# A change to a kernel

A Trainium2 kernel in Tile. Each change is traced through the code before it is run; then its result is given, and at the end why.

## The inputs

From the reference program:

~~~python
D_MODEL = 1024
BATCH = 1
SEQ = 512
DEPTH = 1
CTX_LEN = 256
GRID_W = 64
EPS = 1e-6
HG_HEADS = 4
HG_DK = 128
HG_DV = 128
HG_KDIM = HG_HEADS * HG_DK
HG_WIDTH = HG_HEADS * HG_DV
CHUNK = 32
HY_WIDTH = 512
HY_SHORT = 3
HY_EMB = 33
HY_FILTER_HIDDEN = 64
HY_FILTER_SCALE = 0.05
HY_DECAY_TARGET = 1e-2
HY_FAST_PCT = 0.3
HY_SLOW_PCT = 1.5
SPLIT_POINTS = (HG_KDIM, 2 * HG_KDIM, 3 * HG_KDIM, 3 * HG_KDIM + HG_WIDTH,
                3 * HG_KDIM + 2 * HG_WIDTH, 3 * HG_KDIM + 2 * HG_WIDTH + 3 * HY_WIDTH)
IN_WIDTH = 3 * HG_KDIM + 2 * HG_WIDTH + 3 * HY_WIDTH + 2 * D_MODEL
N_GROUPS = 4
EXPERTS_PER_GROUP = 8
TOP_K = 2
D_EXPERT = 512
kernel_name = "hybrid_hgrn2_hyena_hmoe_dit_block"
F32 = jnp.float32
~~~

The reference program's inputs, by name, type and shape:

~~~text
x: float32 [1, 512, 1024]
c: float32 [1, 1024]
ctx: float32 [1, 256, 1024]
c_ctx: float32 [1024]
ada_w: float32 [1, 1024, 6144]
ada_b: float32 [1, 6144]
norm1_g: float32 [1, 1024]
norm2_g: float32 [1, 1024]
w_in: float32 [1, 1024, 6144]
hgrn_lb: float32 [2, 2, 512]
hgrn_norm_g: float32 [1, 128]
hy_conv_w: float32 [1, 3, 1536]
hy_conv_b: float32 [1, 1536]
hy_filt_w1: float32 [1, 33, 64]
hy_filt_b1: float32 [1, 64]
hy_filt_freq1: float32 [1, 64]
hy_filt_w2: float32 [1, 64, 64]
hy_filt_b2: float32 [1, 64]
hy_filt_freq2: float32 [1, 64]
hy_filt_w3: float32 [1, 64, 1024]
hy_d: float32 [1, 512]
w_proj_a: float32 [1, 512, 1024]
w_proj_b: float32 [1, 512, 1024]
w_out: float32 [1, 1024, 1024]
moe_router_g_w: float32 [1, 1024, 4]
moe_router_g_b: float32 [1, 4]
moe_router_e_w: float32 [1, 4, 1024, 8]
moe_router_e_b: float32 [1, 4, 8]
moe_w_gate: float32 [1, 4, 8, 1024, 512]
moe_w_up: float32 [1, 4, 8, 1024, 512]
moe_w_down: float32 [1, 4, 8, 512, 1024]
final_norm_g: float32 [1024]
~~~

## The kernel

This version passes the check below. Parts that the changes do not touch are left out, as marked.

~~~python
import math
from contextlib import ExitStack
import concourse.bass as bass
import concourse.tile as tile
from concourse import mybir
from concourse.bass import ds
from concourse._compat import with_exitstack
F32 = mybir.dt.float32
F32R = mybir.dt.float32r
BF = mybir.dt.bfloat16
I32 = mybir.dt.int32
AF = mybir.ActivationFunctionType
OP = mybir.AluOpType
AX = mybir.AxisListType
P = 128
T = 512
NT = 4
TC = 256
D = 1024
KD = 8
H = 4
EPS = 1e-6
NE = 32
CAP = 64
NEXTRA = 15
NA = 19
# ... lines 27 to 33 stand in the diff
MAGIC = 12582912.0
C_ID, C_MF, C_MB, C_ONE, C_TRI, C_TOK, C_I8, C_I32, C_HALF, C_N = 0, 128, 256, 384, 512, 640, 644, 652, 684, 686
@with_exitstack
def kernel_body(ctx: ExitStack, tc: tile.TileContext, a, out, dbg=None):
    nc = tc.nc
    V, G = nc.vector, nc.gpsimd
    dbg = dbg or {}
    PSUM = bass.MemoryType.PSUM
    NOSYNC = mybir.DependencyInfo(mybir.DependencyClass.NoSync, mybir.DependencyReason.DATA)
    def dump(name, tile_ap, idx=None):
        if name in dbg:
            dst = dbg[name] if idx is None else dbg[name][idx]
            nc.sync.dma_start(dst, tile_ap)
    const = ctx.enter_context(tc.tile_pool(name="const", bufs=1))
    dram = ctx.enter_context(tc.tile_pool(name="dram", bufs=1, space=bass.MemoryType.DRAM))
    pp = ctx.enter_context(tc.tile_pool(name="pp", bufs=1, space=PSUM))
    base = ctx.enter_context(tc.tile_pool(name="base", bufs=1))
    mid = ctx.enter_context(tc.tile_pool(name="mid", bufs=1))
    front = ExitStack()
    fp = front.enter_context(tc.tile_pool(name="front", bufs=1))
    def ps_mm(shape=(P, 512)):
        return pp.tile(list(shape), F32, name="ps_mm", tag="mm", bufs=4)
    def ps_t(shape=(P, 512)):
        return pp.tile(list(shape), F32, name="ps_t", tag="t", bufs=4)
    def th(name, shape=(P, 512), dt=F32):
        return fp.tile(list(shape), dt, name=name, tag="h", bufs=NB)
    def tj(name, shape=(P, 512), dt=F32):
        return fp.tile(list(shape), dt, name=name, tag="j", bufs=NJ)
    def ta(name, shape=(P, 2, 512), dt=F32):
        return mid.tile(list(shape), dt, name=name, tag="a", bufs=NA)
    def unit(name, shape, dt=F32):
        return base.tile(list(shape), dt, name=name, tag="w8", bufs=NU)
    gate, users = [None], []
    def act(o, i, f, **kw):
        r = nc.scalar.activation(o, i, f, **kw)
        if f not in (AF.Copy, AF.Identity, AF.Square):
            users.append(r)
            if gate[0] is not None:
                tc.add_manual_dep(r.ins, gate[0].ins.name, NOSYNC, reason="activation table")
        return r
# ... lines 74 to 80 left out
    def mm(o, l, r, start=True, stop=True):
        nc.tensor.matmul(o, l, r, start=start, stop=stop)
# ... lines 83 to 86 left out
    def split(view, shape):
        hi = fp.tile(list(shape), F32R, name="wh", tag="wh", bufs=2)
        lo = fp.tile(list(shape), F32R, name="wl", tag="wl", bufs=2)
        act(hi, view, AF.Copy)
        V.tensor_sub(lo, view, hi)
        return hi, lo
    zT = th("zT")
    nc.sync.dma_start(zT[0:33], a["k_z"])
    cst = const.tile([P, C_N], F32, name="cst")
    nc.sync.dma_start(cst, a["k_cst"])
    ident = cst[:, C_ID:C_ID + P]
    maskf = cst[:, C_MF:C_MF + P]
    maskb = cst[:, C_MB:C_MB + P]
    ones_m = cst[:, C_ONE:C_ONE + P]
    fw = const.tile([P, 2, 64], F32, name="fw")
    nc.scalar.dma_start(fw[0:33, 0], a["hy_filt_w1"][0])
    nc.scalar.dma_start(fw[0:64, 1], a["hy_filt_w2"][0])
    cT = const.tile([P, 2, KD], F32, name="cT")
    nc.scalar.dma_start(cT[:, 0, :], a["c"][0].rearrange("(p k) -> p k", k=KD))
    nc.scalar.dma_start(cT[:, 1, :], a["c_ctx"].rearrange("(p k) -> p k", k=KD))
    eps_t = const.tile([P, 1], F32, name="eps_t")
    V.memset(eps_t, EPS)
# ... lines 109 to 120 left out
    rowp = ta("rowp")
    nc.scalar.dma_start(rowp[0:8], a["k_row"])
    G.dma_start(prow[73:81], a["norm1_g"][0].rearrange("(k p) -> k p", p=P))
    G.dma_start(prow[81:97], a["ada_b"][0, 0:2 * D].rearrange("(k p) -> k p", p=P))
    prm = const.tile([P, P], F32, name="prm")
    pt = ps_t((P, P))
    nc.tensor.transpose(pt, prow, ident)
# ... lines 128 to 135 left out
    xs_d = dram.tile([T, D], F32, name="xs_d")
    mrow_d = dram.tile([4, D], F32, name="mrow_d")
    xts = []
    for i in range(NT):
        x = ta("x", (P, D))
        nc.sync.dma_start(x, a["x"][0, i * P:(i + 1) * P, :])
        xts.append(x)
# ... lines 143 to 150 left out
    ada_v = a["ada_w"][0].rearrange("(p k) n -> p k n", k=KD)
    w_in_v = a["w_in"][0].rearrange("(k p) n -> p k n", p=P)
    def ada_rows(c0, ks, p):
        for k in ks:
            aw = unit("aw", (P, 2048))
            nc.sync.dma_start(aw, ada_v[:, k, c0:c0 + 2048])
            for j in range(4):
                mm(p[32 * j:32 * j + 32], ccs[:, k, :], aw[:, j * 512:(j + 1) * 512], k == 0, k == KD - 1)
    def columns2(c0, c1):
        w = unit("wi", (P, 2, KD, P))
        nc.sync.dma_start(w[:, 0], w_in_v[:, :, c0:c0 + P])
        nc.sync.dma_start(w[:, 1], w_in_v[:, :, c1:c1 + P])
        return w[:, 0], w[:, 1]
    def columns(c0):
        w = unit("wi", (P, KD, 256))
        nc.sync.dma_start(w, w_in_v[:, :, c0:c0 + 256])
        return w[:, :, 0:P], w[:, :, P:2 * P]
    ccs = const.tile([P, KD, 32], F32, name="ccs")
    V.memset(ccs, 0.0)
    act_set(SILU)
    for j in range(2):
        act(ccs[:, :, j], cT[:, j, :], AF.Silu)
    def sin_layer(ps, b, f, nm):
        x = th(nm + "a")[0:64]
        V.tensor_scalar(x, ps, prm[0:64, 69 + b:70 + b], prm[0:64, 69 + f:70 + f], op0=OP.add, op1=OP.mult)
        n = th(nm + "n")[0:64]
        V.tensor_scalar(n, x, 1.0 / (2.0 * math.pi), MAGIC, op0=OP.mult, op1=OP.add)
        V.tensor_scalar(n, n, MAGIC, None, op0=OP.subtract)
        V.scalar_tensor_tensor(x, n, -TWO_PI_HI, x, op0=OP.mult, op1=OP.add)
        V.scalar_tensor_tensor(x, n, -TWO_PI_LO, x, op0=OP.mult, op1=OP.add)
        V.tensor_scalar(x, x, 3.1415925, -3.1415925, op0=OP.min, op1=OP.max)
        s = th(nm + "s")[0:64]
        act(s, x, AF.Sin)
        return s
    pz = ps_t()
    mm(pz[0:64], fw[0:33, 0], zT[0:33])
    h1 = sin_layer(pz[0:64], 0, 1, "f1")
    pz = ps_t()
# ... lines 189 to 191 left out
    def rstd_of(x, nm, junk, n=D):
        ss = const.tile([P, 1], F32, name=nm + "s", tag="st", bufs=8)
        act(junk, x, AF.Square, accum_out=ss)
        act(ss, ss, AF.Ln, scale=1.0 / n, bias=eps_t)
        r = const.tile([P, 1], F32, name=nm + "r", tag="st", bufs=8)
        act(r, ss, AF.Exp, scale=-0.5)
        return r
    xn = []
    for i, x in enumerate(xts):
        p = ps_t()
# ... lines 202 to 204 left out
        xn.append(ta("xn", (P, D)))
        r = rstd_of(x, "x", th("junk", (P, D), BF))
        V.tensor_scalar(xn[i], x, r, None, op0=OP.mult)
    pada = ps_mm()
    ada_rows(0, range(KD), pada)
# ... lines 210 to 212 left out
    for m in range(4):
        f = th(f"hf{m}")
        b = th(f"hb{m}")
        for j, dst in ((0, f), (1, b)):
            ph = ps_t()
# ... lines 218 to 224 left out
        hp.append(s)
        hm.append(b)
    def dft(b, srcs_c, srcs_s, new):
        r = []
        for cs, src in ((0, srcs_c), (2, srcs_s)):
            p2 = []
            for par in range(2):
                p = ps_t()
# ... lines 233 to 252 left out
    for kk in range(4):
# ... lines 254 to 262 left out
    hT = [ta("hT", dt=F32R) for k in range(KD)]
# ... lines 264 to 271 left out
    def proj(w, with_ctx=False):
        hi, lo = split(w, (P, KD, P))
# ... lines 274 to 283 left out
        act(u, p, AF.Identity, scale=cw(1, n), bias=cb(n))
# ... lines 285 to 295 left out
        for kk in range(KD // 2):
# ... lines 297 to 327 left out
    Y = []
    for b in range(2):
# ... lines 330 to 332 left out
        for re, s, kr, ks in ((re0, s0, kr0, ks0), (re1, s1, kr1, ks1)):
# ... lines 334 to 343 left out
        A, B, C, Dd = (th(f"Y{n}{b}") for n in range(4))
# ... lines 345 to 358 left out
    for j in range(4):
# ... lines 360 to 372 left out
        hl = ta("yb", dt=F32R)
# ... lines 374 to 395 left out
    Z, ZC, VB, VC, Q, S = {}, {}, {}, {}, {}, {}
# ... lines 397 to 471 left out
    def gla(d, h, lf):
        kk, q = Z[d, h], Q[h]
# ... lines 474 to 482 left out
        V.tensor_sub(r16(Qp), c16, c16[:, :, mid:mid + 1].to_broadcast([P, 16, 32]))
        Ke = th("Ke")
        V.tensor_sub(r16(Ke), c16[:, :, end:end + 1].to_broadcast([P, 16, 32]), c16)
        E = const.tile([P, 4, 4], F32, name="E", tag="E", bufs=2)
        act(E, c[:, end::32].rearrange("p (b l) -> p b l", l=4), AF.Exp)
        Kp = th("Kp")
        act(Kp, Qp, AF.Exp, scale=-1.0)
        act(Qp, Qp, AF.Exp)
        act(Ke, Ke, AF.Exp)
        Qe = c
        act(Qe, c, AF.Exp)
        V.tensor_mul(Qp, Qp, q)
        V.scalar_tensor_tensor(Kp, kk, oml(d, h), Kp, op0=OP.mult, op1=OP.mult)
        V.tensor_mul(Qe, Qe, q)
        V.scalar_tensor_tensor(Ke, kk, oml(d, h), Ke, op0=OP.mult, op1=OP.mult)
        F = const.tile([P, 4, 16], F32, name="F", tag="F", bufs=2)
# ... lines 499 to 519 left out
        G.tensor_mul(r4(KU), r4(Ke), dn[:, :, :, None].to_broadcast([P, 4, 4, 32]))
        Za = th("Za")[:, 0:384].rearrange("p (b l c) -> p b l c", l=3, c=32)
        sa = slice(1, 4) if d == 0 else slice(0, 3)
        G.tensor_mul(Za, r4(Qe)[:, :, sa], fa[:, :, :, None].to_broadcast([P, 4, 3, 32]))
        Zb = th("Zb")[:, 0:256].rearrange("p (b l c) -> p b l c", l=2, c=32)
        sb = slice(2, 4) if d == 0 else slice(0, 2)
        G.tensor_mul(Zb, r4(Qe)[:, :, sb], fb[:, :, :, None].to_broadcast([P, 4, 2, 32]))
        Zi = th("Zi")
        G.tensor_mul(r4(Zi), r4(Qe), up[:, :, :, None].to_broadcast([P, 4, 4, 32]))
        bs = (0, 1, 2) if d == 0 else (3, 2, 1)
        pk = ps_t((P, 3, P))
        for n, b in enumerate(bs):
            nc.tensor.transpose(pk[:, n], KU[:, b * P:(b + 1) * P], ident)
        kut = th("kut")[:, 0:384].rearrange("p (b c) -> p b c", c=P)
        act(kut, pk, AF.Copy)
        pu = ps_t((P, 3, P))
        for n, b in enumerate(bs):
            mm(pu[:, n], kut[:, n], VB[h][:, b])
        s = S[d, h]
        for n, b in enumerate(bs):
            nb = b + 1 if d == 0 else b - 1
            V.scalar_tensor_tensor(s[:, nb], s[:, b], F[:, b, 8:9], pu[:, n], op0=OP.mult, op1=OP.add)
        ps = ps_t((P, 4, P))
        for b in range(4):
            for i in range(4):
                k = slice(b * P + 32 * i, b * P + 32 * i + 32)
# ... lines 546 to 562 left out
        for i in range(4):
            pr = slice(32 * i, 32 * i + 32)
            ts = slice(32 * i, P) if d == 0 else slice(0, 32 * i + 32)
            n = ts.stop - ts.start
            m = (maskf if d == 0 else maskb)[pr, ts]
            V.tensor_mul(at[pr, :, ts], ps[pr, :, ts], m[:, None, :].to_broadcast([32, 4, n]))
        return at, Zi
    def core(h, sgc, sg):
# ... lines 571 to 574 left out
        po = ps_t()
# ... lines 576 to 583 left out
        V.tensor_scalar(ot, po, ng, None, op0=OP.mult)
        sq = th("sq")
        act(sq, po, AF.Square)
        pm = ps_t()
# ... lines 588 to 590 left out
    def readout(ot, sq):
        act(sq, sq, AF.Ln, bias=eps_t)
        act(sq, sq, AF.Exp, scale=-0.5)
# ... lines 594 to 598 left out
    for h in range(4):
        r = sig_head(h)
        if late is not None:
# ... lines 602 to 606 left out
    def branch_cols(j, c0):
        w = unit("wp", (P, 4, 512))
        nc.sync.dma_start(w, wp_v[j][:, :, c0:c0 + 512])
        return [w[:, :, i * P:(i + 1) * P] for i in range(4)]
    def branch(w, y):
        hi, lo = split(w, (P, 4, P))
        p = ps_mm()
        for k in range(4):
            mm3(p, (hi[:, k], lo[:, k]), y[k], k == 0, k == 3)
        return p
    ada = dict(n=0)
    def ada_step():
        half, k = divmod(ada["n"], KD)
        ada["n"] += 1
        c0 = 2048 + 2048 * half
        if k == 0:
            ada["acc"] = [th("acc") for j in range(4)]
        for j in range(4):
            w, acc = th("ada"), ada["acc"][j]
            nc.sync.dma_start(w, ada_v[:, k, c0 + j * 512:c0 + (j + 1) * 512])
            if k == 0:
                V.tensor_scalar(acc, w, ccs[:, k, 0:1], None, op0=OP.mult)
            else:
                V.scalar_tensor_tensor(acc, w, ccs[:, k, 0:1], acc, op0=OP.mult, op1=OP.add)
        if k == KD - 1:
            brow = th("brow")
            G.memset(brow, 0.0)
            nc.scalar.dma_start(brow[0:128:32], a["ada_b"][0, c0:c0 + 2048].rearrange("(j n) -> j n", n=512))
            p = ps_t()
# ... lines 636 to 638 left out
            V.scalar_tensor_tensor(mr, p, float(P), brow, op0=OP.mult, op1=OP.add)
            nc.scalar.dma_start(mrow_d.rearrange("m (j n) -> (m j) n", n=512)[4 * half:4 * half + 4], mr[0:128:32])
    gr = []
    for c in range(2):
        for w in columns(2048 + 256 * c):
            x = tj("g")
            act(x, proj(w), AF.Copy)
            gr.append(x)
            ada_step()
    gb, pb = [], []
    for n in range(8):
        if n % 4 == 0:
            wb = branch_cols(1, n * P)
        x = tj("pb")
        V.tensor_copy(x, branch(wb[n % 4], yb))
        pb.append(x)
        if n % 2 == 0:
            wg = columns(5120 + n * P)
        x = tj("gb")
        act(x, proj(wg[n % 2]), AF.Copy)
        gb.append(x)
        ada_step()
    O[3] = readout(*late)
    act_set(SIGM)
    ya = []
    for h in range(4):
        s = th("sgg")
        act(s, gr[h], AF.Sigmoid)
        G.tensor_mul(s, s, gr[h])
        V.tensor_mul(s, s, O[h])
        dump("y_a", s, h)
        hl = ta("ya", dt=F32R)
        act(hl[:, 0], s, AF.Copy)
        G.tensor_sub(hl[:, 1], s, hl[:, 0])
        ya.append((hl[:, 0], hl[:, 1]))
    w_out_v = a["w_out"][0].rearrange("(k p) d -> p k d", p=P)
    def out_raw(kk, hf):
        w = unit("wo", (P, 4, 512))
        nc.sync.dma_start(w, w_out_v[:, 4 * kk:4 * kk + 4, hf * 512:(hf + 1) * 512])
        return w
    def halves(hi, lo, w):
        act(hi, w, AF.Copy)
# ... lines 681 to 687 stand in the diff
            wg = columns(4096 + n * P)
        if n % 4 == 0:
            wa = branch_cols(0, n * P)
        act(gb[n], gb[n], AF.Sigmoid)
        G.tensor_mul(gb[n], gb[n], pb[n])
        e = tj("ga")
        act(e, proj(wg[n % 2]), AF.Sigmoid)
        V.tensor_mul(e, e, branch(wa[n % 4], ya))
        G.tensor_add(e, e, gb[n])
        dump("mixed", e, n)
        hl = ta("mix", dt=F32R)
        act(hl[:, 0], e, AF.Copy)
        V.tensor_sub(hl[:, 1], e, hl[:, 0])
        mix.append((hl[:, 0], hl[:, 1]))
        if n < 4:
            ada_step()
        if n in (3, 5):
            w = out_raw(n // 4, 0)
            for k in range(4):
                wo0.append(halves(th("woh", dt=F32R), th("wol", dt=F32R), w[:, k]))
    act_set(EXPLN)
    xacc = []
    for i in range(NT):
# ... lines 711 to 716 stand in the diff
            mm3(p, tuple(m[:, i * P:(i + 1) * P] for m in mix[k]), wo[k], k == 0, k == KD - 1)
# ... lines 718 to 773 stand in the diff
    post = ctx.enter_context(tc.tile_pool(name="post", bufs=1, reuse_waits="tile"))
    def pt_(name, shape, tag=None, bufs=1, dt=F32):
        return post.tile(list(shape), dt, name=name, tag=tag or name, bufs=bufs)
    def unit2(name, shape, n):
        if n < NV:
            return stream.tile(list(shape), F32, name=name, tag="va", bufs=NV)
# ... lines 780 to 791 stand in the diff
        return pt_(name, [P] + list(shape), dt=dt)
    tri_b = rt("tri_b", (P,), BF)
    V.tensor_copy(tri_b, cst[:, C_TRI:C_TRI + P])
    one_b = rt("one_b", (P,), BF)
# ... lines 796 to 801 stand in the diff
        v = rt(nm + "v", (NT, n))
        V.tensor_tensor(v, x, m[:, :, None].to_broadcast([P, NT, n]), op=OP.is_ge)
        V.scalar_tensor_tensor(v, v, -8.0, i8[:, None, 0:n].to_broadcast([P, NT, n]), op0=OP.mult, op1=OP.add)
        mi = rt(nm + "i", (NT,))
        V.tensor_reduce(mi, v, axis=AX.X, op=OP.min)
        oh = rt(nm + "o", (NT, n))
        V.tensor_tensor(oh, v, mi[:, :, None].to_broadcast([P, NT, n]), op=OP.is_equal)
# ... lines 809 to 815 stand in the diff
    oh1, m1 = first_max(el, 8, "r1")
    el2 = rt("el2", (NT, 8))
    V.scalar_tensor_tensor(el2, oh1, -1e30, el, op0=OP.mult, op1=OP.add)
# ... lines 819 to 840 stand in the diff
    V.tensor_tensor(eg, L[:, :, 0:4], gm[:, :, None].to_broadcast([P, NT, 4]), op=OP.subtract)
    act(eg, eg, AF.Exp)
    ptop = rt("ptop", (NT,))
    V.tensor_reduce(ptop, eg, axis=AX.X, op=OP.add)
    V.reciprocal(ptop, ptop)
    W = rt("W", (2, NT))
    V.tensor_sub(W[:, 1], m2, m1)
    act(W[:, 1], W[:, 1], AF.Exp)
    V.tensor_scalar(W[:, 0], W[:, 1], 1.0, None, op0=OP.add)
    V.reciprocal(W[:, 0], W[:, 0])
    V.tensor_mul(W[:, 0], W[:, 0], ptop)
# ... lines 852 to 874 stand in the diff
        ring[0] += 1
        w = unit("ew", (P, k, 2048 // k)) if n < NU else unit2("ew", (P, k, 2048 // k), n - NU)
        ks = slice(k * half, k * half + k)
# ... lines 878 to 897 stand in the diff
            for i in range(NT):
                mm(p[64 * hh:64 * hh + 64], oh[:, i, sel[hh]].bitcast(F32), auxs[hh][:, i, :], i == 0, i == NT - 1)
        si = pt_("si", (P, 4), "si", 4)
        V.tensor_copy(si[:, 0:2], p)
        return si
    def spread(si, half=None):
        o = pt_("ohw", (P, T), "ohw", 2, F32R)
        if half is None:
            V.tensor_scalar(o, iota, si[:, 0:1], None, op0=OP.is_equal)
# ... lines 907 to 990 stand in the diff
        V.tensor_copy(au[:, :, 0], aux[:, :, 0, 0])
        V.tensor_tensor(t, aux[:, :, :, 1], qb, op=OP.mult)
        V.tensor_reduce(au[:, :, 1], t, axis=AX.X, op=OP.add)
# ... lines 994 to 1066 stand in the diff
    nc.scalar.dma_start(fg, a["final_norm_g"][None, :].to_broadcast([P, D]))
    act_set(EXPLN)
    for i in range(NT):
        o = ta("o", (P, D))
        r = rstd_of(xacc[i], "f", o)
        V.scalar_tensor_tensor(o, xacc[i], r, fg, op0=OP.mult, op1=OP.mult)
        nc.sync.dma_start(out[0, i * P:(i + 1) * P], o)
_INS = ['x', 'c', 'ctx', 'c_ctx', 'ada_w', 'ada_b', 'norm1_g', 'norm2_g', 'w_in', 'hgrn_lb', 'hgrn_norm_g',
        'hy_conv_w', 'hy_conv_b', 'hy_filt_w1', 'hy_filt_b1', 'hy_filt_freq1', 'hy_filt_w2', 'hy_filt_b2',
        'hy_filt_freq2', 'hy_filt_w3', 'hy_d', 'w_proj_a', 'w_proj_b', 'w_out', 'moe_router_g_w',
        'moe_router_g_b', 'moe_router_e_w', 'moe_router_e_b', 'moe_w_gate', 'moe_w_up', 'moe_w_down',
        'final_norm_g']
def constants():
    import numpy as np
    f = np.float32
    p = np.arange(P)
    cst = np.zeros((P, C_N), f)
    cst[:, C_ID:C_ID + P] = np.eye(P)
    cst[:, C_MF:C_MF + P] = p[:, None] <= p[None, :]
    cst[:, C_MB:C_MB + P] = p[:, None] >= p[None, :]
    cst[:, C_ONE:C_ONE + P] = 1.0 / P
    cst[:, C_TRI:C_TRI + P] = p[:, None] < p[None, :]
    cst[:, C_TOK:C_TOK + 4] = np.arange(4)[None, :] * P + p[:, None] + 1
    cst[:, C_I32:C_I32 + 32] = np.arange(32)[None, :]
    cst[:, C_HALF] = p < 64
    cst[:, C_HALF + 1] = p >= 64
    cst[:, C_I8:C_I8 + 8] = np.arange(8)[None, :]
    q = D // 4
    om = (f(1.0) / np.power(f(10000.0), np.arange(q, dtype=f) / f(q), dtype=f)).astype(f)
    def emb(n):
        g = (np.arange(n, dtype=f)[:, None] * om[None, :]).astype(np.float64)
        return np.concatenate([np.sin(g), np.cos(g)], axis=1).astype(f)
    t = np.arange(T)
    row = np.stack([emb(8), (np.arange(8)[:, None] == t[None, :] // 64).astype(f)], axis=1)
    cpos = emb(64)[p % 64]
    order = np.concatenate([2 * np.arange(256), 2 * np.arange(256) + 1])
    tl = np.linspace(0.0, 1.0, T, dtype=f)
    bands = 16
    ang = ((f(2.0 * math.pi) * np.arange(T, dtype=f) / f(T))[:, None]
           * np.linspace(1e-4, bands - 1, bands, dtype=f)[None, :]).astype(np.float64)
    z = np.concatenate([tl[:, None], np.cos(ang), -np.sin(ang)], axis=1).astype(f)
    z = np.ascontiguousarray(z[order].T)
# ... lines 1109 to 1112 left out
    th = [((fr * (te + s)) % 2048) * (np.pi / 1024.0) for s in (0, 1)]
    mats = [np.cos(th[0]), np.cos(th[1]), np.sin(th[0]), np.sin(th[1])]
    tabf = np.stack([m.T.reshape(2, P, 256).transpose(1, 0, 2) for m in mats], axis=1).astype(f)
    tabi = np.stack([(m / 512.0).reshape(2, P, 256).transpose(1, 0, 2) for m in mats], axis=1).astype(f)
    return {k: np.ascontiguousarray(v) for k, v in
            dict(k_cst=cst, k_row=row, k_cpos=cpos, k_z=z, k_dec=dec, k_tabf=tabf, k_tabi=tabi).items()}
def build(nc, inputs, dbg_shapes=None):
# ... lines 1120 to 1127 left out
    out = nc.dram_tensor("out_0_dram", (1, T, D), F32, kind="ExternalOutput").ap()
# ... lines 1129 to 1139 left out
~~~

## The check

Each version is built for the chip and then run in the instruction-level simulator with its race detector on. The run must end, and the outputs must be finite and agree with the reference within bounds. A version can fail by a data race, a semaphore race, a deadlock, NaN or inf, wrong values, a read of memory that it has not written, or a refusal by the build. The simulator fills memory that was never written with NaN and refuses most reads of bytes that still belong to an earlier tile. Tile gives a tile its slot at its first write; tiles of one tag take their slots in the order in which the code first writes them, while other ready work may be reordered; a deadlock over slots is found when the kernel is built. The race detector takes semaphore waits and drains, with what follows from them, as order. Queue order serves between TensorE's matmuls and transposes, except in the row-tile case below; on another engine it does not order a compute instruction's write after an earlier compute instruction's read, whatever the distance. It also counts as data races, when nothing orders them, two engines on one PSUM bank and 32-partition quadrant, reads included; two matmuls from different row tiles of one tiling mode into one bank and quadrant; and two Pool instructions in which different Q7 cores both read or both write the same 16 partitions, the cores being counted from each operand's start partition. A wait on an engine's compute instruction covers its earlier compute instructions. Most reads of SBUF or PSUM bytes last written under another tensor's name are refused, padding included.

## Change 1, to the kernel above

~~~diff
--- before.py
+++ after.py
@@ -27,7 +27,9 @@
 NB = 23
 NJ = 14
 NU = 3
-N8 = 9
+N8 = 10
+FIX = 4
+BIG = 16
 NV = 5
 TWO_PI_HI = 6.28125
 TWO_PI_LO = 2.0 * math.pi - 6.28125
@@ -681,7 +683,7 @@
         V.tensor_sub(lo, w, hi)
         return hi, lo
     def row(m, tile_):
-        nc.scalar.dma_start(tile_, mrow_d[m:m + 1, :].to_broadcast([P, D]))
+        nc.gpsimd.dma_start(tile_, mrow_d[m:m + 1, :].to_broadcast([P, D]))
     mix, wo0 = [], []
     for n in range(8):
         if n % 2 == 0:
@@ -711,6 +713,18 @@
         x = ta("xacc", (P, D))
         nc.scalar.dma_start(x, xs_d[i * P:(i + 1) * P, :])
         xacc.append(x)
+    gt1 = fp.tile([P, D], F32, name="gt1", tag="wh", bufs=2)
+    row(0, gt1)
+    raw1 = [out_raw(kk, 1) for kk in range(2)]
+    wr = fp.tile([P, KD, 36], F32, name="wr", tag="wl", bufs=2)
+    nc.scalar.dma_start(wr[:, :, 0:4], a["moe_router_g_w"][0].rearrange("(k p) g -> p k g", p=P))
+    for g in range(4):
+        nc.scalar.dma_start(wr[:, :, 4 + 8 * g:12 + 8 * g], a["moe_router_e_w"][0, g].rearrange("(k p) e -> p k e", p=P))
+    c0 = const.tile([P, 36], F32, name="c0")
+    nc.scalar.dma_start(c0[:, 0:4], a["moe_router_g_b"].to_broadcast([P, 4]))
+    nc.scalar.dma_start(c0[:, 4:36], a["moe_router_e_b"].rearrange("o g e -> o (g e)").to_broadcast([P, 32]))
+    L = const.tile([P, NT, 36], F32, name="L")
+    ss = const.tile([P, 2, NT], F32, name="ss")
     def out_proj(i, hf, wo):
         p = ps_mm()
         for k in range(KD):
@@ -718,56 +732,75 @@
         t = tj("wt")
         V.tensor_mul(t, p, gt1[:, hf * 512:(hf + 1) * 512])
         xs = xacc[i][:, hf * 512:(hf + 1) * 512]
-        G.tensor_add(xs, xs, t)
-    gt1 = fp.tile([P, D], F32, name="gt1", tag="wh", bufs=2)
-    row(0, gt1)
-    raw1 = [out_raw(kk, 1) for kk in range(2)]
+        V.tensor_add(xs, xs, t)
+        act(t, xs, AF.Square, accum_out=ss[:, hf, i:i + 1])
+    def router(i, hf):
+        p = ps_t((P, 4, P))
+        for j in range(4):
+            nc.tensor.transpose(p[:, j], xacc[i][:, hf * 512 + j * P:hf * 512 + (j + 1) * P], ident)
+        xT = tj("xT", (P, 4, P))
+        V.tensor_copy(xT, p)
+        p = ps_t((P, 36))
+        for j in range(4):
+            mm(p, xT[:, j], wr[:, 4 * hf + j], j == 0, j == 3)
+        if hf == 0:
+            V.tensor_copy(L[:, i], p)
+        else:
+            V.tensor_add(L[:, i], L[:, i], p)
+    def modulation():
+        mrk = th("mrk", (P, P))
+        nc.gpsimd.dma_start(mrk[0:16], mrow_d[1:3].rearrange("m (k p) -> (m k) p", p=P))
+        nc.gpsimd.dma_start(mrk[16:24], a["norm2_g"][0].rearrange("(k p) -> k p", p=P))
+        mk = const.tile([P, 3, KD], F32, name="mk")
+        p = ps_t((P, 24))
+        nc.tensor.transpose(p, mrk[0:24], ident[0:24, 0:24])
+        V.tensor_copy(mk.rearrange("p m k -> p (m k)"), p)
+        V.scalar_tensor_tensor(mk[:, 1], mk[:, 1], 1.0, mk[:, 2], op0=OP.add, op1=OP.mult)
+        mp = const.tile([P, 3, KD], F32, name="mp")
+        nc.gpsimd.dma_start(mp[:, 0:2], mrow_d[1:3].rearrange("m (p k) -> p m k", k=KD))
+        nc.gpsimd.dma_start(mp[:, 2], a["norm2_g"][0].rearrange("(p k) -> p k", k=KD))
+        G.scalar_tensor_tensor(mp[:, 1], mp[:, 1], 1.0, mp[:, 2], op0=OP.add, op1=OP.mult)
+        s2w = ta("s2w", (P, KD, P))
+        G.tensor_copy(s2w, mk[:, 0][:, :, None].to_broadcast([P, KD, P]))
+        p = ps_t((P, 36))
+        for k in range(KD):
+            mm(p, s2w[:, k], wr[:, k], k == 0, k == KD - 1)
+        V.tensor_add(c0, c0, p)
+        V.tensor_tensor(wr, wr, mk[:, 1][:, :, None].to_broadcast([P, KD, 36]), op=OP.mult)
+        return mk, mp
+    wo1 = []
     for i in range(NT):
         out_proj(i, 0, wo0)
-    wo1 = []
-    for k in range(KD):
-        if k < 6:
-            hl = tj("woh", dt=F32R), tj("wol", dt=F32R)
+        for k in range(2 * i, 2 * i + 2):
+            if k < 6:
+                hl = tj("woh", dt=F32R), tj("wol", dt=F32R)
+            else:
+                hl = fp.tile([P, 2, 512], F32R, name="wo", tag=("wh", "wl")[k - 6], bufs=2)
+                hl = hl[:, 0], hl[:, 1]
+            wo1.append(halves(*hl, raw1[k // 4][:, k % 4]))
+        if i == 0:
+            mk, mp = modulation()
         else:
-            hl = fp.tile([P, 2, 512], F32R, name="wo", tag=("wh", "wl")[k - 6], bufs=2)
-            hl = hl[:, 0], hl[:, 1]
-        wo1.append(halves(*hl, raw1[k // 4][:, k % 4]))
-    wr = const.tile([P, KD, 36], F32, name="wr")
-    nc.scalar.dma_start(wr[:, :, 0:4], a["moe_router_g_w"][0].rearrange("(p k) g -> p k g", k=KD))
-    for g in range(4):
-        nc.scalar.dma_start(wr[:, :, 4 + 8 * g:12 + 8 * g], a["moe_router_e_w"][0, g].rearrange("(p k) e -> p k e", k=KD))
-    rb = const.tile([P, 36], F32, name="rb")
-    nc.scalar.dma_start(rb[:, 0:4], a["moe_router_g_b"].to_broadcast([P, 4]))
-    nc.scalar.dma_start(rb[:, 4:36], a["moe_router_e_b"].rearrange("o g e -> o (g e)").to_broadcast([P, 32]))
-    L = const.tile([P, NT, 36], F32, name="L")
-    n2b = ta("n2b", (P, D))
-    nc.scalar.dma_start(n2b, a["norm2_g"].to_broadcast([P, D]))
-    g2b = ta("g2b", (P, D))
-    row(2, g2b)
-    s2b = fp.tile([P, D], F32, name="s2b", tag="wl", bufs=2)
-    row(1, s2b)
-    V.scalar_tensor_tensor(g2b, g2b, 1.0, n2b, op0=OP.add, op1=OP.mult)
-    h2 = []
+            router(i - 1, 0)
+    V.tensor_scalar(ss[:, 0], ss[:, 0], 1.0 / D, EPS, op0=OP.mult, op1=OP.add)
+    hh2 = []
+    def finish(i):
+        router(i, 1)
+        r = const.tile([P, 1], F32, name="r2", tag="st", bufs=8)
+        act(r, ss[:, 1, i:i + 1], AF.Ln, scale=1.0 / D, bias=ss[:, 0, i:i + 1])
+        act(r, r, AF.Exp, scale=-0.5)
+        V.scalar_tensor_tensor(L[:, i], L[:, i], r, c0, op0=OP.mult, op1=OP.add)
+        dump("x_new", xacc[i], i)
+        hi, lo = ta("h2h", (P, D), F32R), ta("h2l", (P, D), F32R)
+        act(hi, xacc[i], AF.Copy, scale=r)
+        G.scalar_tensor_tensor(lo, xacc[i], r, hi, op0=OP.mult, op1=OP.subtract)
+        hh2.append((hi, lo))
+    router(NT - 1, 0)
     for i in range(NT):
         out_proj(i, 1, wo1)
-        x = xacc[i]
-        h = ta("h2", (P, D))
-        h2.append(h)
-        dump("x_new", x, i)
-        r = rstd_of(x, "x", h)
-        V.scalar_tensor_tensor(h, x, r, g2b, op0=OP.mult, op1=OP.mult)
-        V.tensor_add(h, h, s2b)
-        dump("h2", h, i)
-        hT2 = ta("hT2", (P, KD, P))
-        for k in range(0, KD, 4):
-            p = ps_t((P, 4, P))
-            for j in range(4):
-                nc.tensor.transpose(p[:, j], h[:, k + j::8], ident)
-            act(hT2[:, k:k + 4], p, AF.Copy)
-        p = ps_t((P, 36))
-        for k in range(KD):
-            mm(p, hT2[:, k], wr[:, k], k == 0, k == KD - 1)
-        V.tensor_add(L[:, i], p, rb)
+        if i > 0:
+            finish(i - 1)
+    finish(NT - 1)
     dump("L", L)
     front.close()
     stream = ctx.enter_context(tc.tile_pool(name="stream", bufs=1, reuse_waits="tile"))
@@ -780,12 +813,6 @@
         return post.tile(list(shape), F32, name=name, tag="vb", bufs=N8 - NV)
     gt2 = ta("gt2", (P, D))
     row(3, gt2)
-    hh2 = []
-    for i in range(NT):
-        hi, lo = ta("h2h", (P, D), F32R), ta("h2l", (P, D), F32R)
-        act(hi, h2[i], AF.Copy)
-        (G if i < 2 else V).tensor_sub(lo, h2[i], hi)
-        hh2.append((hi, lo))
     i8 = cst[:, C_I8:C_I8 + 8]
     i32 = cst[:, C_I32:C_I32 + 32]
     def rt(name, shape, dt=F32):
@@ -796,6 +823,11 @@
     V.memset(one_b, 1.0)
     iota = rt("iota", (T,))
     G.iota(iota, pattern=[[1, T]], base=1, channel_multiplier=0, allow_small_or_imprecise_dtypes=True)
+    def one_hot(pl, n):
+        oh = pt_("oh", (P, NT, 4, CAP), "oh", 1, F32R)
+        V.tensor_tensor(oh[:, :, 0:n], iota[:, None, None, 0:CAP].to_broadcast([P, NT, n, CAP]),
+                        pl[:, :, :, None].to_broadcast([P, NT, n, CAP]), op=OP.is_equal)
+        return oh
     def first_max(x, n, nm):
         m = rt(nm + "m", (NT,))
         V.tensor_reduce(m, x, axis=AX.X, op=OP.max)
@@ -809,7 +841,7 @@
         return oh, m
     ohg, gm = first_max(L[:, :, 0:4], 4, "rg")
     le = L[:, :, 4:36].rearrange("p t (g e) -> p t g e", g=4)
-    prod = rt("prod", (NT, 4, 8))
+    prod = pt_("prod", [P, NT, 4, 8], "r32", 2)
     V.tensor_tensor(prod, le, ohg[:, :, :, None].to_broadcast([P, NT, 4, 8]), op=OP.mult)
     el = rt("el", (NT, 8))
     V.tensor_reduce(el, prod.rearrange("p t g e -> p t e g"), axis=AX.X, op=OP.add)
@@ -819,22 +851,20 @@
     oh2, m2 = first_max(el2, 8, "r2")
     A2 = rt("A2", (NT, 4, 8), BF)
     A1 = rt("A1", (NT, 4, 8), BF)
-    A = rt("A", (NT, NE), BF)
+    A = rt("A", (NT + 1, NE), BF)
+    V.memset(A[:, NT], 0.0)
     ohgb = ohg[:, :, :, None].to_broadcast([P, NT, 4, 8])
     V.tensor_tensor(A1, ohgb, oh1[:, :, None, :].to_broadcast([P, NT, 4, 8]), op=OP.mult)
     V.tensor_tensor(A2, ohgb, oh2[:, :, None, :].to_broadcast([P, NT, 4, 8]), op=OP.mult)
     A1f, A2f = (x.rearrange("p t g e -> p t (g e)") for x in (A1, A2))
-    V.tensor_add(A, A1f, A2f)
-    pre = rt("pre", (NT + 1, NE), BF)
-    V.memset(pre[:, 0], 0.0)
+    V.tensor_add(A[:, 0:NT], A1f, A2f)
+    pq = ps_t((P, NT + 1, NE))
+    mm(pq, tri_b, A, True, False)
     for i in range(NT):
-        V.tensor_add(pre[:, i + 1], pre[:, i], A[:, i])
-    pq = ps_t((P, NT + 1, NE))
-    mm(pq[:, 0:NT], tri_b, A, True, False)
-    mm(pq[:, 0:NT], one_b, pre[:, 0:NT], False, True)
-    mm(pq[:, NT], one_b, pre[:, NT], True, True)
+        mm(pq[:, i + 1:], one_b, A[:, i:i + 1].to_broadcast([P, NT - i, NE]), False, i == NT - 1)
     place = rt("place", (NT, NE))
-    V.scalar_tensor_tensor(place, pq[:, 0:NT], 1.0, A, op0=OP.add, op1=OP.mult)
+    V.scalar_tensor_tensor(place, pq[:, 0:NT], 1.0, A[:, 0:NT], op0=OP.add, op1=OP.mult)
+    oh0 = one_hot(place[:, :, 0:4], 4)
     cnt = rt("cnt", (NE,))
     V.tensor_copy(cnt, pq[:, NT])
     eg = rt("eg", (NT, 4))
@@ -852,23 +882,23 @@
     V.tensor_mul(W[:, 1], W[:, 0], W[:, 1])
     aux = rt("aux", (NT, NE, 2))
     V.tensor_copy(aux[:, :, :, 0], cst[:, C_TOK:C_TOK + 4][:, :, None].to_broadcast([P, NT, NE]))
-    t1 = rt("wt1", (NT, NE))
+    t1 = pt_("t1", [P, NT, NE], "r32", 2)
     V.tensor_tensor(t1, A1f, W[:, 0][:, :, None].to_broadcast([P, NT, NE]), op=OP.mult)
-    t2 = rt("wt2", (NT, NE))
+    t2 = pt_("t2", [P, NT, NE], "r32", 2)
     V.tensor_tensor(t2, A2f, W[:, 1][:, :, None].to_broadcast([P, NT, NE]), op=OP.mult)
     V.tensor_add(aux[:, :, :, 1], t1, t2)
-    xo = rt("xo", (3, NE))
-    V.tensor_scalar(xo[:, 0], cnt, float(CAP), None, op0=OP.is_gt)
-    for m in range(2, T // CAP):
-        V.scalar_tensor_tensor(xo[:, 0], cnt, float(m * CAP), xo[:, 0], op0=OP.is_gt, op1=OP.add)
-    V.tensor_tensor_scan(xo[:, 2], one_b[:, 0:NE], xo[:, 0], 0.0, op0=OP.mult, op1=OP.add)
-    V.tensor_sub(xo[:, 1], xo[:, 2], xo[:, 0])
     act_set(SILU)
     wsrc = [a["moe_w_gate"][0].rearrange("g j (p k) f -> (g j) p k f", k=8),
             a["moe_w_up"][0].rearrange("g j (p k) f -> (g j) p k f", k=8),
             a["moe_w_down"][0].rearrange("g j (p k) d -> (g j) p k d", k=4)]
-    wd_k = a["moe_w_down"][0].rearrange("g j (k p) d -> (g j) p k d", p=P)
     ring = [0]
+    swap = {}
+    def expert(s):
+        if s < FIX:
+            return s
+        if s not in swap:
+            swap[s] = nc.values_load(ids[0:1, s:s + 1], engines=[mybir.EngineType.SP], min_val=0, max_val=NE - 1)
+        return swap[s]
     def fetch(u, e, half):
         k = 4 if u < 2 else 2
         n = ring[0] % (NU + N8)
@@ -878,20 +908,19 @@
         if isinstance(e, int):
             nc.sync.dma_start(w, wsrc[u][e][:, ks])
         else:
-            src = wd_k if u == 2 else wsrc[u]
-            nc.sync.dma_start(w, src[ds(e, 1)].rearrange("o p k f -> (o p) k f")[:, ks])
-        return w
-    def load2(u, es):
+            nc.sync.dma_start(w, wsrc[u][ds(e, 1)].rearrange("o p k f -> (o p) k f")[:, ks])
+        return [w[:, i] for i in range(k)]
+    def fetch_a(u, e, half):
+        w = [ta("ew", (P, 2, 512)) for i in range(2)]
+        for i in range(2):
+            nc.sync.dma_start(w[i], wsrc[u][e][:, 4 * half + 2 * i:4 * half + 2 * i + 2])
+        return [w[i // 2][:, i % 2] for i in range(4)]
+    def load2(u, j):
         r = [[], []]
         for half in range(2):
             for hh in range(2):
-                r[hh].append(fetch(u, es[hh], half))
+                r[hh] += (fetch_a if u == 1 and half == 1 and j == 0 else fetch)(u, expert(2 * j + hh), half)
         return r
-    def one_hot(pl, n):
-        oh = pt_("oh", (P, NT, 4, CAP), "oh", 1, F32R)
-        V.tensor_tensor(oh[:, :, 0:n], iota[:, None, None, 0:CAP].to_broadcast([P, NT, n, CAP]),
-                        pl[:, :, :, None].to_broadcast([P, NT, n, CAP]), op=OP.is_equal)
-        return oh
     def slot_info(oh, sel, auxs):
         p = ps_t((P, 2))
         for hh in range(2):
@@ -907,84 +936,146 @@
         else:
             V.tensor_scalar(o, iota, si[:, 0:1], half, op0=OP.is_equal, op1=OP.mult)
         return o
-    def gather(oh, n):
-        xg = [ta("xg", (P, KD, P)) for m in range(0, n, 2)]
-        for k in range(0, KD, 2):
+    def gather(oh, n, xg, ks):
+        for k in range(*ks, 2):
             p = ps_t((P, 2, 4, CAP))
             for j in range(2):
                 for i in range(NT):
                     for part in (1, 0):
                         mm(p[:, j, 0:n], hh2[i][part][:, k + j::8], oh[:, i, 0:n], i == 0 and part == 1,
                            i == NT - 1 and part == 0)
-            for m in range(0, n, 2):
-                w = min(2, n - m)
-                o = xg[m // 2][:, k:k + 2].rearrange("p k (a b) -> p k a b", b=CAP)[:, :, 0:w]
-                if m == 0:
-                    act(o, p[:, :, m:m + w], AF.Copy)
-                else:
-                    V.tensor_copy(o, p[:, :, m:m + w])
-        return xg
+            for j in range(2):
+                g, s = (mp[:, m, k + j:k + j + 1] for m in (1, 0))
+                for m in range(0, n, 2):
+                    w = min(2, n - m)
+                    o = xg[m // 2][:, k + j, 0:w * CAP].rearrange("p (a b) -> p a b", b=CAP)
+                    if m == 0:
+                        act(o, p[:, j, m:m + w], AF.Identity, scale=g, bias=s)
+                    else:
+                        V.tensor_scalar(o, p[:, j, m:m + w], g, s, op0=OP.mult, op1=OP.add)
+    def infos(oh, q):
+        return [slot_info(oh, (2 * m, 2 * m + 1), [aux[:, :, 4 * q + 2 * m + hh] for hh in range(2)])
+                for m in range(2)]
     def prepare(q):
         oh = one_hot(place[:, :, 4 * q:4 * q + 4], 4)
-        xg = gather(oh, 4)
-        return [(xg[m], slot_info(oh, (2 * m, 2 * m + 1), [aux[:, :, 4 * q + 2 * m + hh] for hh in range(2)]))
-                for m in range(2)]
-    def hidden(j, xg):
-        gu = []
+        xg = [ta("xg", (P, KD, P)) for m in range(2)]
+        gather(oh, 4, xg, (0, KD))
+        return list(zip(xg, infos(oh, q)))
+    def hidden(j, xg, more=None, xe=None):
+        gu, ge = [], []
         for u in range(2):
-            w = load2(u, (2 * j, 2 * j + 1))
+            w = load2(u, j)
             p = ps_mm()
             for k in range(KD):
+                if k == 4 and more is not None:
+                    more()
+                    more = None
                 for hh in range(2):
-                    mm(p[64 * hh:64 * hh + 64], xg[:, k, 64 * hh:64 * hh + 64], w[hh][k // 4][:, k % 4],
-                       k == 0, k == KD - 1)
+                    mm(p[64 * hh:64 * hh + 64], xg[:, k, 64 * hh:64 * hh + 64], w[hh][k], k == 0, k == KD - 1)
             gu.append(p)
-        hd = pt_("hd", (P, 512), "hid", 2)
+            if xe is not None:
+                ge.append(one_mm(xe, w[0]))
+        hd = pt_("hd", (P, 512), "hid", 1)
         act(hd, gu[0], AF.Silu)
         V.tensor_mul(hd, hd, gu[1])
-        return hd
+        return hd if xe is None else (hd, one_hidden(ge))
     def turn(hd):
         p = ps_t((P, 4, P))
         for k in range(4):
             nc.tensor.transpose(p[:, k], hd[:, k::4], ident)
-        hT = pt_("hT", (P, 4, P), "hT", 2)
+        hT = pt_("hT", (P, 4, P), "hT", 1)
         act(hT, p, AF.Copy)
         return hT
-    def down(j, hT, si):
-        w = load2(2, (2 * j, 2 * j + 1))
+    def parts(yf, n):
+        yh, yl = ta("yh", dt=F32R), ta("yl", dt=F32R)
+        for hf in range(n):
+            act(yh[:, hf], yf[:, hf], AF.Copy)
+            G.tensor_sub(yl[:, hf], yf[:, hf], yh[:, hf])
+        return yh, yl
+    def down(j, hT, si, he=None, sie=None):
+        w = load2(2, j)
         py = [ps_mm() for hf in range(2)]
         for k in range(4):
             for hf in range(2):
                 for hh in range(2):
                     mm(py[hf][64 * hh:64 * hh + 64], hT[:, k, 64 * hh:64 * hh + 64],
-                       w[hh][k // 2][:, k % 2, hf * 512:(hf + 1) * 512], k == 0, k == 3)
-        yf, yh, yl = ta("y"), ta("yh", dt=F32R), ta("yl", dt=F32R)
+                       w[hh][k][:, hf * 512:(hf + 1) * 512], k == 0, k == 3)
+        yf = ta("y")
         for hf in range(2):
             V.scalar_tensor_tensor(yf[:, hf], py[hf], si[:, 1:2], gt2[:, hf * 512:(hf + 1) * 512],
                                    op0=OP.mult, op1=OP.mult)
-            act(yh[:, hf], yf[:, hf], AF.Copy)
-            G.tensor_sub(yl[:, hf], yf[:, hf], yh[:, hf])
-        return spread(si), yh, yl
-    def add_back(ow, yh, yl):
+        yh, yl = parts(yf, 2)
+        if he is not None:
+            one_add(sie, *one_down(he, w[0], sie))
+        return si, yh, yl
+    def add(i, hf, ow, yh, yl):
+        p = ps_t()
+        mm(p, ow[:, i * P:(i + 1) * P], yl, True, False)
+        mm(p, ow[:, i * P:(i + 1) * P], yh, False, True)
+        xs = xacc[i][:, hf * 512:(hf + 1) * 512]
+        V.tensor_add(xs, xs, p)
+    def spread(si, half=None):
+        o = pt_("ohw", (P, T), "ohw", 2, F32R)
+        if half is None:
+            V.tensor_scalar(o, iota, si[:, 0:1], None, op0=OP.is_equal)
+        else:
+            V.tensor_scalar(o, iota, si[:, 0:1], half, op0=OP.is_equal, op1=OP.mult)
+        return o
+    def add_back(si, yh, yl):
+        ow = spread(si)
         for i in range(NT):
             for hf in range(2):
-                p = ps_t()
-                mm(p, ow[:, i * P:(i + 1) * P], yl[:, hf], True, False)
-                mm(p, ow[:, i * P:(i + 1) * P], yh[:, hf], False, True)
-                xs = xacc[i][:, hf * 512:(hf + 1) * 512]
-                V.tensor_add(xs, xs, p)
+                add(i, hf, ow, yh[:, hf], yl[:, hf])
+    def one_gather(pl, au):
+        oh = one_hot(pl, 1)
+        xe = ta("xe", (P, KD, P))
+        gather(oh, 1, [xe], (0, KD))
+        return xe, slot_info(oh, (0, 0), [au, au])
+    def one_mm(xe, w):
+        p = ps_mm((P, P, 2))
+        for k in range(KD):
+            for hh in range(2):
+                mm(p[64 * hh:64 * hh + 64], xe[:, k, 0:CAP],
+                   w[k].rearrange("p (c k) -> p c k", k=4)[:, :, 2 * hh:2 * hh + 2], k == 0, k == KD - 1)
+        return p
+    def one_hidden(ge):
+        t = ta("he").rearrange("p a b -> p (a b)")
+        hd, hT = t[:, 0:256].rearrange("p (c k) -> p c k", k=2), t[:, 256:512].rearrange("p (k a b) -> p k a b", k=2, a=2)
+        act(hd, ge[0], AF.Silu)
+        V.tensor_mul(hd, hd, ge[1])
+        p = ps_t((P, 2, 2, CAP))
+        for k in range(2):
+            nc.tensor.transpose(p[:, k], hd[:, :, k], ident)
+        act(hT, p, AF.Copy)
+        return hT
+    def one_down(hT, w, si):
+        py = ps_mm()
+        for k in range(4):
+            for hf in range(2):
+                mm(py[64 * hf:64 * hf + 64], hT[:, k % 2, k // 2], w[k][:, hf * 512:(hf + 1) * 512], k == 0, k == 3)
+        yf = ta("y")
+        for hf in range(2):
+            r = slice(64 * hf, 64 * hf + 64)
+            V.scalar_tensor_tensor(yf[r, 0], py[r], si[r, 1:2], gt2[r, hf * 512:(hf + 1) * 512],
+                                   op0=OP.mult, op1=OP.mult)
+        return parts(yf, 1)
+    def one_add(si, yh, yl):
+        for hf in range(2):
+            ow = spread(si, cst[:, C_HALF + hf:C_HALF + hf + 1])
+            for i in range(NT):
+                add(i, hf, ow, yh[:, 0], yl[:, 0])
     def extra(n):
-        q = pt_("q", (P, 3, NE), "xq", 1)
+        q = pt_("q", (P, NT, NE), "r32", 2)
         V.tensor_scalar(q[:, 0], xo[:, 1], n, None, op0=OP.is_le)
         V.scalar_tensor_tensor(q[:, 0], xo[:, 2], n, q[:, 0], op0=OP.is_gt, op1=OP.mult)
         s = pt_("s", (P, 4), "xs", 1)
-        V.scalar_tensor_tensor(q[:, 1], q[:, 0], 1.0, i32, op0=OP.mult, op1=OP.mult, accum_out=s[:, 0:1])
+        V.scalar_tensor_tensor(q[:, 1], q[:, 0], 1.0, idf, op0=OP.mult, op1=OP.mult, accum_out=s[:, 0:1])
         V.tensor_scalar(q[:, 1], xo[:, 1], n, -1.0, op0=OP.subtract, op1=OP.add)
         V.scalar_tensor_tensor(q[:, 2], q[:, 1], float(CAP), q[:, 0], op0=OP.mult, op1=OP.mult, accum_out=s[:, 1:2])
         ei = pt_("ei", (P, 1), "ei", 1, I32)
         V.tensor_copy(ei, s[:, 0:1])
         e = nc.values_load(ei[0:1, 0:1], engines=[mybir.EngineType.SP], min_val=0, max_val=NE - 1)
-        t = pt_("t", (P, NT, NE), "xt", 1)
+        t = pt_("t", (P, NT, NE), "r32", 2)
         au = pt_("au", (P, NT, 2), "xau", 1)
         pl = pt_("pl", (P, NT, 1), "xpl", 1)
         qb = q[:, 0][:, None, :].to_broadcast([P, NT, NE])
@@ -994,73 +1085,81 @@
         V.tensor_tensor(t, place, qb, op=OP.mult)
         V.tensor_reduce(pl[:, :, 0], t, axis=AX.X, op=OP.add)
         V.tensor_scalar(pl, pl, s[:, 1:2], None, op0=OP.add)
-        oh = one_hot(pl, 1)
-        xg = gather(oh, 1)[0]
-        si = slot_info(oh, (0, 0), [au, au])
-        ow = [spread(si, cst[:, C_HALF + hf:C_HALF + hf + 1]) for hf in range(2)]
-        gu = []
-        for u in range(2):
-            w = [fetch(u, e, half) for half in range(2)]
-            p = ps_mm((P, 256))
-            for k in range(KD):
-                for hh in range(2):
-                    mm(p[64 * hh:64 * hh + 64], xg[:, k, 0:CAP], w[k // 4][:, k % 4, 256 * hh:256 * hh + 256],
-                       k == 0, k == KD - 1)
-            gu.append(p)
-        hd = pt_("hd", (P, 256), "hid", 2)
-        act(hd, gu[0], AF.Silu)
-        V.tensor_mul(hd, hd, gu[1])
-        p = ps_t((P, 2, 2, CAP))
-        for k in range(2):
-            nc.tensor.transpose(p[:, k], hd[:, k * P:(k + 1) * P], ident)
-        hT = pt_("hT", (P, 2, 2, CAP), "hT", 2)
-        act(hT, p, AF.Copy)
-        w = [fetch(2, e, half) for half in range(2)]
-        py = ps_mm()
-        for k in range(4):
-            for hf in range(2):
-                mm(py[64 * hf:64 * hf + 64], hT[:, k % 2, k // 2], w[k // 2][:, k % 2, hf * 512:(hf + 1) * 512],
-                   k == 0, k == 3)
-        yf, yh, yl = ta("y"), ta("yh", dt=F32R), ta("yl", dt=F32R)
-        y = yf[:, 0]
-        for hf in range(2):
-            r = slice(64 * hf, 64 * hf + 64)
-            V.scalar_tensor_tensor(y[r], py[r], si[r, 1:2], gt2[r, hf * 512:(hf + 1) * 512], op0=OP.mult, op1=OP.mult)
-        act(yh[:, 0], y, AF.Copy)
-        G.tensor_sub(yl[:, 0], y, yh[:, 0])
-        for i in range(NT):
-            for hf in range(2):
-                p = ps_t()
-                mm(p, ow[hf][:, i * P:(i + 1) * P], yl[:, 0], True, False)
-                mm(p, ow[hf][:, i * P:(i + 1) * P], yh[:, 0], False, True)
-                xs = xacc[i][:, hf * 512:(hf + 1) * 512]
-                V.tensor_add(xs, xs, p)
-    nx = rt("nx", (1,))
-    V.memset(nx, 0.0)
-    ready = prepare(0)
+        xe, si = one_gather(pl, au)
+        ge = [one_mm(xe, fetch(u, e, 0) + fetch(u, e, 1)) for u in range(2)]
+        one_add(si, *one_down(one_hidden(ge), fetch(2, e, 0) + fetch(2, e, 1), si))
+    xgs = [ta("xg", (P, KD, P)) for m in range(2)]
+    gather(oh0, 4, xgs, (0, 4))
+    hd = hidden(0, xgs[0], lambda: gather(oh0, 4, xgs, (4, KD)))
+    ready = list(zip(xgs, infos(oh0, 0)))
+    cm = rt("cm", (NE,))
+    V.scalar_tensor_tensor(cm, i32, float(FIX), cnt, op0=OP.is_ge, op1=OP.mult)
+    tm = rt("tm", (2,))
+    sel = rt("sel", (2, NE))
+    V.tensor_reduce(tm[:, 0:1], cm, axis=AX.X, op=OP.max)
+    V.tensor_scalar(cm, cm, tm[:, 0:1], -64.0, op0=OP.is_ge, op1=OP.mult)
+    V.tensor_add(cm, cm, i32)
+    V.tensor_reduce(tm[:, 1:2], cm, axis=AX.X, op=OP.min)
+    V.tensor_scalar(sel[:, 0], cm, tm[:, 1:2], None, op0=OP.is_equal)
+    V.tensor_scalar(sel[:, 1], sel[:, 0], -1.0, 1.0, op0=OP.mult, op1=OP.add)
+    def exchange(x, n, nm):
+        sb, nb = (sel[:, m][:, None, :].to_broadcast([P, n, NE]) for m in range(2))
+        t = pt_("t", (P, NT, NE), "r32", 2)[:, 0:n]
+        v = rt(nm, (n, 2))
+        V.tensor_tensor(t, x, sb, op=OP.mult)
+        V.tensor_reduce(v[:, :, 0], t, axis=AX.X, op=OP.add)
+        V.tensor_copy(v[:, :, 1], x[:, :, BIG])
+        V.tensor_tensor(t, sb, v[:, :, 1:2].to_broadcast([P, n, NE]), op=OP.mult)
+        V.tensor_tensor(x, x, nb, op=OP.mult)
+        V.tensor_tensor(x, x, t, op=OP.add)
+        V.tensor_copy(x[:, :, BIG], v[:, :, 0])
+    idf = rt("idf", (NE,))
+    V.tensor_copy(idf, i32)
+    exchange(idf[:, None, :], 1, "xi")
+    ids = rt("ids", (NE,), I32)
+    V.tensor_copy(ids, idf)
+    exchange(place, NT, "xp")
+    exchange(aux[:, :, :, 1], NT, "xa")
+    exchange(cnt[:, None, :], 1, "xc")
+    V.tensor_scalar(cnt[:, BIG:BIG + 1], cnt[:, BIG:BIG + 1], -float(CAP), None, op0=OP.add)
+    xo = rt("xo", (3, NE))
+    V.tensor_scalar(xo[:, 0], cnt, float(CAP), None, op0=OP.is_gt)
+    for m in range(2, T // CAP):
+        V.scalar_tensor_tensor(xo[:, 0], cnt, float(m * CAP), xo[:, 0], op0=OP.is_gt, op1=OP.add)
+    V.tensor_tensor_scan(xo[:, 2], one_b[:, 0:NE], xo[:, 0], 0.0, op0=OP.mult, op1=OP.add)
+    V.tensor_sub(xo[:, 1], xo[:, 2], xo[:, 0])
+    nxi = rt("nxi", (1,), I32)
+    V.tensor_copy(nxi, xo[:, 2, NE - 1:NE])
+    JB = BIG // 2
     xg, si = ready.pop(0)
-    hd = hidden(0, xg)
-    y = None
+    y, be, bs = None, None, None
     for j in range(NE // 2):
         if j % 2 == 1 and j < NE // 2 - 1:
             ready += prepare((j + 1) // 2)
+        if j == JB - 1:
+            pb_ = rt("pb_", (NT, 1))
+            V.tensor_scalar(pb_, place[:, :, BIG:BIG + 1], -float(CAP), None, op0=OP.add)
+            be, bs = one_gather(pb_, aux[:, :, BIG])
         hT = turn(hd)
         if y is not None:
             add_back(*y)
-        y = down(j, hT, si)
+        if j == JB:
+            y = down(j, hT, si, he, bs)
+        else:
+            y = down(j, hT, si)
         if ready:
             xg, si = ready.pop(0)
-            hd = hidden(j + 1, xg)
-        if j == 7:
-            add_back(*y)
-            y = None
-            extra(nx)
+            if j + 1 == JB:
+                hd, he = hidden(j + 1, xg, xe=be)
+            else:
+                hd = hidden(j + 1, xg)
     add_back(*y)
-    nxi = rt("nxi", (1,), I32)
-    V.tensor_copy(nxi, xo[:, 2, NE - 1:NE])
+    V.tensor_scalar(place[:, :, BIG], place[:, :, BIG], -float(CAP), None, op0=OP.add)
+    nx = rt("nx", (1,))
+    V.memset(nx, -1.0)
     rv = nc.values_load(nxi[0:1, 0:1], min_val=0, max_val=NEXTRA)
-    with tc.If(rv > 1):
-        with tc.For_i(1, NEXTRA + 1, 1):
+    with tc.If(rv > 0):
+        with tc.For_i(0, NEXTRA, 1):
             V.tensor_scalar(nx, nx, 1.0, None, op0=OP.add)
             extra(nx)
     fg = ta("fg", (P, D))
~~~

### Trace

1. Hunks in order.
 - Constants: N8 9→10; FIX=4 and BIG=16 are new.
 - `row` moves to the Pool DMA queue.
 - `gt1` (tag wh), `wr` (tag wl), `c0`, `L` and `ss` are set up earlier.
 - `out_proj` adds on Vector and squares into `ss`. New: `router`, `modulation`, `finish`; the h2 block goes.
 - The hh2 block goes; `one_hot` moves.
 - Tag r32 (2 slots) takes prod, t1, t2, q, t.
 - `A` has NT+1 rows and `pre` goes.
 - New: `expert`, `fetch_a` (tag a), and list-valued weights.
 - `gather` applies scale and shift. hid and hT drop to one slot. New: `one_*` helpers, `exchange`, a second chunk for slot BIG, a loop from 0.

2. Tags wh and wl, two 4096 B slots each. wh holds `gt1`, then "wo" for k=6. wl holds `wr` (8*36*4 = 1152 B), then "wo" for k=7. Every `split` tile comes before them and has its readers before them. No third live tile exists.

3. Tag j, 14 slots. `wo1` keeps 12 (k<6, two each), which leaves two for `wt` and `xT`. `wt` ends at the Square and `xT` at its four matmuls. Neither waits for a later j tile, so i=0, i=1 and i=3 all progress.

4. Does the folded normalisation compute the same logits? `mrk` rows 0:16 hold rows 1 and 2 as (k p), and rows 16:24 hold norm2_g. Only `mrk[0:24]` is transposed, so unwritten rows are not read. `mk[:,1]` becomes (scale+1)*g. `c0` gains shift@wr before `wr` is scaled; Tile orders that write after the PE reads. `router` transposes features hf*512+j*128+p against `wr[:, 4*hf+j]`, which is also (k p). `finish` gives L*r+c0. These agree.

5. `ss`: hf=0 columns are filled for i=0..3, then `ss[:, 0]` becomes sum/D+EPS. `finish` reads `ss[:,1,i]` with scale 1/D and that bias, after `out_proj(i,1)`. Each column is written before its read.

6. Tag a, 19 slots. mix 8, xacc 4 and s2w make 13. Before `out_proj(3,1)` only `finish(0)` and `finish(1)` have run: 8+4+4=16. `finish(2)` makes 18 even if mix lingers, and `finish(3)` follows the last readers of mix. Then xacc 4, hh2 8 and gt2 give 13. `xgs` makes 15, and `fetch_a` runs for two hh with two tiles each: 19, exactly full. Their readers are the matmuls of `hidden(0)`, which need no further a tile.

7. Middle trips with six free a slots. At j=7: xg8, xg9, xe, and yh6/yl6 until `add_back`, then yf7, yh7, yl7: six. In `hidden(8)`: xg8, xg9, xe, yh7, yl7, he: six. At j=8 yf8, yh8, yl8 join xg9 and he. The extra yf, yh, yl then need he's slot, whose last readers are the PE matmuls ahead of that yf. The peak is xg9+yh8+yl8+3 = 6. `extra` uses five.

8. Tag si has four slots. `down` now returns `si` instead of a spread result, so si6 lives until `add_back` at j=7. Then si6, si7, si8, si9 and `bs` make five. Does this deadlock? `bs` waits for si6; si6 needs only `spread(si6)`, later in the code on Vector. That spread needs an ohw slot (two, both free after earlier adds) and nothing from `bs`. It is ready work that may go ahead, and no si tile is overtaken. The pending `bs` result holds one t bank of four, so the other PE work proceeds. There is no cycle. At j=9 si8, si9 and two new ones make four.

9. PSUM mm, four banks: gu0, ge0, gu1, ge1 in `hidden(8)` fill them after py of `down(7)` is read. `down(8)` takes two and one. In `pq`, `mm(pq, tri_b, A, True, False)` starts all 160 columns. Later matmuls add A[:, i] to rows i+1..4, i=0 four rows, i=3 one. Row 4 of `A` is set to 0. Counts and prefixes are right, with one start in the bank.

10. hid and hT with one slot: `turn(j)` reads hd(j) before `hidden(j+1)` writes it; hT(j) follows `down(j-1)`. r32: prod ends before t2; in `extra`, q and t are two. The tag oh goes in code order: oh0's last reader, `infos(oh0, 0)`, precedes `prepare(1)`.

11. Layout of the extra expert: column 4c+2hh+k2 goes to hd[64hh+slot, c, k2]. The transpose gives hT[:, k%2, k//2] = feature 4p+k, matching (p k) rows of w_down. `fetch` lists four [P,1024] rows over two halves. `mp` uses (p k), matching the `k + j::8` slices. Empty slots now hold the shift, but their weight is 0 and index 0 misses iota, which starts at 1.

12. The exchange: `cm` picks the first maximum among indices ≥4 (index-64 is the minimum). The swap is right even when that index is 16. Slots 0..3 are untouched, so oh0 stays valid. `idf`, `ids`, `place`, the aux weights and `cnt` all swap. `expert(4)` is first called in `hidden(2)`, after `ids`. Count 16 loses 64, and `pb_` = place-64 handles ranks 65..128. place[BIG] itself drops by 64 only after the loop. `extra` from n=0 subtracts 64*(n-start+1), with e from swapped `idf`. `nx` starts at -1. Fifteen trips cover rv.

13. Space. Post: va and vb 81920; iota, oh, ohw, hid, hT 14336; the small tiles about 6400. base 24576, mid 77824, visible const about 6500: about 211500 of about 212,800 B. Some const tiles stand in left-out lines and padding is not exact, so the total cannot be closed. Against the passing version: +8192, −4096 (hid, hT), −1152 (wr), −1408 (r32), −256 (`pre` less the growth of `A`), plus about 970 of new tiles: roughly +2 KiB. This stays open.

14. Legality. `G.scalar_tensor_tensor` has all operands in SBUF from partition 0, so the PSUM ban does not apply; the Trainium skill does not say whether Pool takes this form with a pointer scalar. `ACTIVATE` with pointer scale and bias is stated by the ScalarE page. In `one_down` all Vector operands start at the same partition, 0 or 64. Each Vector instruction has at most one PSUM tensor. `c0` is a parameter or local in the earlier helpers, so its new use shadows nothing. The second `spread` repeats the first.

15. Weighing. No certain fault is found. The riskiest new access is the fifth si tile at j=7, closed by `ow = spread(si)` in `add_back`, which is ready without it. The open risks are the SBUF total (H) and a builder rule on Pool. The version is expected to pass.

Verdict before the run: it passes the check (chance of passing: 74 in 100).

### Result

The version was refused by the build.

~~~text
ValueError: I-4323: Engine Pool is invalid for TensorScalarPtr instruction. Must be DVE. A scalar_tensor_tensor runs only on the Vector engine (DVE), and the compiler refuses the program. Use nc.vector.scalar_tensor_tensor
  line 1236, in kernel: arrays = build(nc, inputs)
  line 1230, in build: kernel_body(tc, aps, out, dbg)
  line 782, in kernel_body: mk, mp = modulation()
  line 762, in modulation: G.scalar_tensor_tensor(mp[:, 1], mp[:, 1], 1.0, mp[:, 2], op0=OP.add, op1=OP.mult)
~~~

## Why change 1 failed

Another version passed the same check. Against the failing version:

~~~diff
--- before.py
+++ after.py
@@ -759,7 +759,8 @@
         mp = const.tile([P, 3, KD], F32, name="mp")
         nc.gpsimd.dma_start(mp[:, 0:2], mrow_d[1:3].rearrange("m (p k) -> p m k", k=KD))
         nc.gpsimd.dma_start(mp[:, 2], a["norm2_g"][0].rearrange("(p k) -> p k", k=KD))
-        G.scalar_tensor_tensor(mp[:, 1], mp[:, 1], 1.0, mp[:, 2], op0=OP.add, op1=OP.mult)
+        G.tensor_mul(mp[:, 1], mp[:, 1], mp[:, 2])
+        G.tensor_add(mp[:, 1], mp[:, 1], mp[:, 2])
         s2w = ta("s2w", (P, KD, P))
         G.tensor_copy(s2w, mk[:, 0][:, :, None].to_broadcast([P, KD, P]))
         p = ps_t((P, 36))
@@ -793,7 +794,12 @@
         dump("x_new", xacc[i], i)
         hi, lo = ta("h2h", (P, D), F32R), ta("h2l", (P, D), F32R)
         act(hi, xacc[i], AF.Copy, scale=r)
-        G.scalar_tensor_tensor(lo, xacc[i], r, hi, op0=OP.mult, op1=OP.subtract)
+        if i < NT - 1:
+            V.scalar_tensor_tensor(lo, xacc[i], r, hi, op0=OP.mult, op1=OP.subtract)
+        else:
+            t = ta("h2", (P, D))
+            act(t, xacc[i], AF.Copy, scale=r)
+            G.tensor_sub(lo, t, hi)
         hh2.append((hi, lo))
     router(NT - 1, 0)
     for i in range(NT):
~~~

The build stops at the first `scalar_tensor_tensor` issued on the Pool engine, in `modulation()`: `G.scalar_tensor_tensor(mp[:, 1], mp[:, 1], 1.0, mp[:, 2], op0=OP.add, op1=OP.mult)`, with `G = nc.gpsimd`. The rule comes from the message: this instruction is a `TensorScalarPtr`, and its engine "Must be DVE". Shapes, memory and values play no part. The scalar here is the constant 1.0, and the call is still refused.

The change adds a second call of the same form in `finish`: `G.scalar_tensor_tensor(lo, xacc[i], r, hi, op0=OP.mult, op1=OP.subtract)`. The trace back names only the first, since `modulation()` runs at i == 0, before any `finish`. The second would meet the same rule (not run).

The repair cures both. In `modulation` it writes `G.tensor_mul(mp[:, 1], mp[:, 1], mp[:, 2])` and then `G.tensor_add(mp[:, 1], mp[:, 1], mp[:, 2])`. That gives scale*g + g, equal to (scale+1)*g apart from rounding. In `finish`, tiles 0 to 2 use `V.scalar_tensor_tensor`. The last tile scales into `t` through `act` and subtracts with `G.tensor_sub`, two forms that the kernel already uses.

On a chip. The build refuses this version, so no program exists and nothing reaches a chip.

The trace in hindsight. Step 14 went wrong. It quoted `G.scalar_tensor_tensor`, said that the Trainium skill does not settle whether Pool takes it, and went on; step 15 left "a builder rule on Pool" as an open risk under a forecast of a pass. Only the PSUM ban and the start partition had been tested. The printed code gave a warning: every `scalar_tensor_tensor` printed of the version before is issued by `V`, while `G` does only `tensor_mul`, `tensor_add`, `tensor_sub`, `memset`, `iota` and DMAs. The two calls were the first of their kind on that engine in the printed code.

Step 12 says the swap is right "even when that index is 16", and that holds: `x[:, :, BIG]` is saved, cleared by `nb`, restored by `t`, and overwritten with the same value. In step 6 the count for `finish(3)` needs one more tag `a` tile, `t`, in the repaired version only.

To carry over. When a change issues an operation on Pool that the kernel has so far issued only on Vector, check that engine's right to the instruction itself, besides its operands. `scalar_tensor_tensor` is refused on Pool even with a constant scalar and all operands in SBUF.
